# A change to a kernel

A Trainium2 kernel in raw Bass. Each change is traced through the code before it is run; then its result is given, and at the end why.

## The inputs

From the reference program:

~~~python
D_MODEL = 1024
BATCH = 1
SEQ = 256
DEPTH = 1
N_DIFF_HEADS = 4
DIFF_HEAD_DIM = 64
DIFF_V_DIM = 2 * DIFF_HEAD_DIM
DIFF_WIDTH = N_DIFF_HEADS * DIFF_V_DIM
N_MLSTM_HEADS = 4
MLSTM_QK_DIM = 64
MLSTM_V_DIM = 128
MLSTM_WIDTH = N_MLSTM_HEADS * MLSTM_V_DIM
MIX_WIDTH = DIFF_WIDTH + MLSTM_WIDTH
CONV_WIDTH = 4
CHUNK = 64
Q_BLOCK = 128
D_FF = 4 * D_MODEL
ROPE_THETA = 10000.0
EPS = 1e-6
IN_SIZES = (
    N_DIFF_HEADS * 2 * DIFF_HEAD_DIM,
    N_DIFF_HEADS * 2 * DIFF_HEAD_DIM,
    DIFF_WIDTH,
    N_MLSTM_HEADS * MLSTM_QK_DIM,
    N_MLSTM_HEADS * MLSTM_QK_DIM,
    MLSTM_WIDTH,
    MLSTM_WIDTH,
    N_MLSTM_HEADS,
    N_MLSTM_HEADS,
)
IN_WIDTH = sum(IN_SIZES)
IN_OFFSETS = tuple(int(o) for o in np.cumsum(IN_SIZES)[:-1])
CONV_CH = 2 * N_MLSTM_HEADS * MLSTM_QK_DIM
DEPTH_2 = 2
N_HEADS = 16
HEAD_DIM = D_MODEL // N_HEADS
ROPE_DIM = HEAD_DIM // 4
ROPE_THETA_2 = 500000.0
ATTN_SCALE = HEAD_DIM ** -0.5
N_DIL = len(DILATED_PAIRS)
BAND_BLOCK = 128
def setup_inputs(seed=0):
    out = dict(first_inputs(seed))
    for name, value in second_inputs(seed + 1).items():
        if name != "x":
            out[name + "_2"] = value
    return out
def setup_inputs(seed=0):
    import zlib
    import numpy as np
    out = dict(_drawn_inputs(seed))
    spreads = {}
    factors = {'conv_b': 5.146,
     'b_igate': 8.0,
     'lambda_q2': 5.863,
     'lambda_k2': 8.0,
     'a_q_norm_2': 5.524,
     'a_k_norm_2': 6.022,
     'b_q_norm_2': 7.272,
     'b_k_norm_2': 7.165,
     'ffn_conv_b_2': 8.0,
     'lambda_q1': 8.0,
     'lambda_k1': 8.0}
    for name, (base, spread) in spreads.items():
        noise = np.random.default_rng([zlib.crc32(name.encode()), seed]).standard_normal(out[name].shape)
        drawn = base * np.exp(spread * noise) if base else spread * noise
        out[name] = __import__('jax').numpy.asarray(drawn.astype(out[name].dtype))
    for name, factor in factors.items():
        out[name] = (out[name] * factor).astype(out[name].dtype)
    return out
~~~

## The kernel

This version passes the check below. Parts that the changes do not touch are left out, as marked.

~~~python
from contextlib import ExitStack, contextmanager
import numpy as np
import concourse.bass as bass
import concourse.mybir as mybir
F32 = mybir.dt.float32
F32R = mybir.dt.float32r
ALU = mybir.AluOpType
ACT = mybir.ActivationFunctionType
AX = mybir.AxisListType
P = 128
S = 256
TOK = S // P
D = 1024
KT = D // P
HD = 64
# ... lines 16 to 21 left out
VD = 128
# ... lines 23 to 27 left out
ROT = 16
# ... lines 29 to 50 left out
    for qt in range(TOK):
        tq = token_at[qt * P:(qt + 1) * P][:, None]
        own = token_at[qt * P:(qt + 1) * P][None, :]
        for g, ks in ((0, token_at[None, :]), (1, own), (2, own)):
# ... lines 55 to 91 left out
class Plan:
# ... lines 93 to 116 left out
    def at(self, s, key, k, i=0):
        per = s.per.get(key, 0) if s.trips > 1 else 0
        v = s.base.get(key, 0) + k
        return v if per == 0 else i * per + v
    def filled(self, s, name, i=0):
        bank, n = s.use[name]
        return self.at(s, ("bank", bank), n + 1, i)
    def free(self, s, name, i=0):
        bank, n = s.use[name]
        return self.at(s, ("bank", bank), n, i)
# ... lines 127 to 136 left out
def turn_stage(name, **more):
    return Stage(name, uses=[(f"h{j}", 4 + j) for j in range(4)], counts={"hiT": 8, **more})
def row_out_quarters():
    return [None] * 3 + ["r2"] + [None] * 3 + ["r3"]
def row_out_uses():
    return [("r0", 0), ("r2", 2), ("r1", 1), ("r3", 3)]
# ... lines 143 to 151 stand in the diff
        uses=[("dq0", 0), ("dq1", 1), ("gate_t", 7), ("dk0", 2), ("dk1", 3)]
        + [("mqk0", 4), ("mqk1", 5), ("mqk2", 6), ("mqk3", 7)]
        + [("dv0", 0), ("dv1", 1), ("gate_m", 4), ("qt0", 6), ("qt1", 7), ("mv0", 2), ("mv1", 3)]
        + [("kt0", 6), ("kt1", 7)],
        quarters=[None] * 3 + ["dq1"] + [None] * 3 + ["dk1"] + [None] * 3 + ["mqk3"]
        + [None] * 3 + ["dv1"] + [None] * 3 + ["mv1"],
        counts={"gates": 5, "lnf": 2, "gate_w": 2, "rot": 4, "cv": 4, "conv": 4, "ecv": 1, "mqk": 2, "dve_step": 12,
                "act_step": 2})
    uses = [("mo0", 4), ("mo1", 5)]
    for u in range(2 * NH1):
        uses += [(f"sA{u}", 0), (f"sB{u}", 1), (f"p{u}", 2), (f"o{u}", 3)]
    for h in range(NH1):
        uses += [(f"m{h}", 6), (f"ls{h}", 7)] + ([(f"lo{h - 1}", 6)] if h else [])
    mix = Stage("mix", uses=uses + [(f"lo{NH1 - 1}", 6)], quarters=[None] * 3 + ["mo1"],
                counts={"prob": 8, "pd": 8, "oms": 12, "wm": 4, "gated": 4, "orstd": 1, "osq": 3,
# ... lines 167 to 220 left out
def blocks_kernel(nc, ins, out, at_const, at_col, at_row):
    plan = make_plan()
    st = plan.stage
    at, filled, free = plan.at, plan.filled, plan.free
    with ExitStack() as ctx:
# ... lines 226 to 229 left out
        ps = ctx.enter_context(nc.psum_tensor("ps", [P, 8, 512], F32))
# ... lines 231 to 241 left out
        hid = sb("hid", [P, 4, S])
        qT = sb("qT", [P, 12, S])
        oT_hi = sb("oT_hi", [P, KT, S], F32R)
        oT_lo = sb("oT_lo", [P, KT, S], F32R)
        kT = sb("kT", [P, 12, S])
        vv = sb("vv", [P, TOK, 1536])
        sm = sb("sm", [P, 2, 512])
        prob = sb("prob", [P, 3, 512])
# ... lines 250 to 273 left out
        ident = const("ident")
        gm = xn[0:4, :, :].rearrange("p t (r s) -> p (t r) s", s=S)
        scaled = o_sb[:, 0, :].rearrange("p (f s) -> p f s", s=S)
        diag = o_sb[:, 1, 0:TOK * P].rearrange("p (t c) -> p t c", t=TOK)
        rbc = o_sb[:, 1, TOK * P:TOK * P + S]
        rope_r = o_sb[:, 1, 512:512 + 64 * TOK].rearrange("p (c t d) -> p c t d", c=2, t=TOK)
        pdf = qT[:, 8:11, :]
# ... lines 281 to 286 stand in the diff
                cell[name] = (sum(m for _, m in cell.values()), n)
            a, m = cell[name]
            return small[:, a:a + m]
        mqkT = kT[:, 4:8, :]
        turned_keys = prob
        lsm = hid[:].rearrange("p (a b) s -> p a (b s)", a=2)
        wmat = u32[:].rearrange("p (a s) -> p a s", a=2)
        def vm(tok):
            return vv[:, tok, 512:512 + 4 * 132].rearrange("p (h c) -> p h c", c=132)
        full = [sem(f"full{b}") for b in range(8)]
        drained = [sem(f"drained{b}") for b in range(8)]
        loaded = [sem(f"loaded{q}") for q in range(SLOTS)]
        hi_done = [sem(f"hi_done{q}") for q in range(SLOTS)]
        lo_done = [sem(f"lo_done{q}") for q in range(SLOTS)]
        used = [sem(f"used{q}") for q in range(SLOTS)]
        s = {n: sem(n) for n in (
# ... lines 303 to 309 stand in the diff
            return drained[stg.use[name][0]], filled(stg, name, i)
        def is_free(stg, name, i=0):
            return drained[stg.use[name][0]], free(stg, name, i)
        def bank(stg, name):
            return stg.use[name][0]
        def was_read(stg, n, i):
            by = stg.released[n]
            if isinstance(by, str):
                return is_full(stg, by, i)
# ... lines 319 to 321 left out
        def after_sum(name, rows_):
            return [[is_drained(st[name], f"{rows_}{2 * t + h}") for h in range(2)] for t in range(TOK)]
# ... lines 324 to 345 left out
        def _(sp):
# ... lines 347 to 360 left out
            def load_rows(stg, i, n0, nq, w, t0):
                for q in range(nq):
# ... lines 363 to 365 left out
                    r0 = (t0 + q) * P
# ... lines 367 to 419 left out
            for b, (t, h) in enumerate(((0, 0), (0, 1), (1, 0), (1, 1))):
                sp.wait_ge(*is_drained(st["ffn_b_tail"], f"acc{2 * t + h}"))
# ... lines 422 to 424 left out
        def units_a(hf):
            mask = const("mask_a", "p (t c) -> p t c", dict(t=TOK))
            for pr in range(4):
                for qt in range(TOK):
                    own = slice(qt * P, (qt + 1) * P)
                    yield dict(k=hf * 4 + pr, qt=qt, W=512, mask=mask[:, qt, :], residues=True,
                               scores=[(0, 256, pr, slice(0, S)), (256, 128, 4 + pr, own), (384, 128, 8 + pr, own)],
                               values=[(0, pr * P), (1, pr * P), (qt, 512 + pr * P), (qt, 1024 + pr * P)])
        def units_b(hf):
            mask = const("causal")
            for pr in range(4):
                for qt in range(TOK):
                    W = (qt + 1) * P
                    yield dict(k=hf * 4 + pr, qt=qt, W=W, mask=mask[:, 2 * P - W:2 * P], residues=False,
                               scores=[(0, W, pr, slice(0, W))], values=[(t, pr * P) for t in range(qt + 1)])
        def units_diff():
            for pr in range(NH1):
# ... lines 442 to 455 stand in the diff
            return 3 * g + 1
        @block.tensor
        def _(pe):
            def await_weights(stg, n, i):
                slot = plan.slot(stg, n)
# ... lines 461 to 466 left out
            def dense_rows(stg, i, n0, names, turned=None, tiles=range(KT), after=None, of=(aT_hi, aT_lo), ready=None):
                for k in tiles:
                    if ready:
                        pe.wait_ge(*ready[k])
                    q, kk = divmod(k, 2)
                    slot = await_weights(stg, n0 + q, i)
                    if turned and kk == 0:
                        pe.wait_ge(*is_drained(st[turned], f"h{q}"))
                    wh, wl = (w[:, slot, kk * 512:(kk + 1) * 512] for w in (w_hi, w_lo))
                    for t in range(TOK):
                        o = ps[:, bank(stg, names[t]), :]
                        if k == 0:
                            pe.wait_ge(*is_free(stg, names[t], i))
                        ah, al = (a[:, k, t * P:(t + 1) * P] for a in of)
                        pe.matmul(o, ah, wh, start=(k == 0), stop=False)
                        pe.matmul(o, ah, wl, start=False, stop=False)
                        last = pe.matmul(o, al, wh, start=False, stop=(k == KT - 1))
                        if k == KT - 1:
                            last.then_inc(full[bank(stg, names[t])], 1)
                    if kk == 1 and q < 3:
                        signal(stg, n0 + q, last)
                    if kk == 1 and after and q in after:
                        after[q]()
            def dense_cols(stg, i, n0, names, turned=None, after=None):
                for q in range(4):
                    slot = await_weights(stg, n0 + q, i)
                    if turned:
                        pe.wait_ge(*is_drained(st[turned], f"h{q}"))
                    for kk in range(2):
                        k = 2 * q + kk
                        for f in range(4):
# ... lines 498 to 500 left out
                            if k == 0:
                                pe.wait_ge(*is_free(stg, names[f], i))
# ... lines 503 to 505 left out
                            if k == KT - 1:
                                last.then_inc(full[bank(stg, names[f])], 1)
# ... lines 508 to 511 left out
            def last_rows(stg, n0, name, t, tiles=range(KT), of=(aT_hi, aT_lo)):
                b = bank(stg, name)
                o = ps[:, b, :]
                for k in tiles:
                    q, kk = divmod(k, 2)
                    slot = await_weights(stg, n0 + q, 0)
                    if k == 0:
                        pe.wait_ge(*is_free(stg, name))
# ... lines 520 to 524 left out
                    if k == KT - 1:
                        last.then_inc(full[b], 1)
                    elif t == TOK - 1 and kk == 1:
                        signal(stg, n0 + q, last)
            def last_down(stg, n0, tiles, t, h, release):
                for f in tiles:
# ... lines 531 to 538 left out
                    if end:
                        last.then_inc(full[2 * t + h], 1)
# ... lines 541 to 554 left out
            def turn(stg, src, order, t, ks):
                for k in ks:
                    b = bank(stg, f"h{k // 2}")
                    if t == 0 and k % 2 == 0:
                        pe.wait_ge(*is_free(stg, f"h{k // 2}"))
# ... lines 560 to 566 left out
                    if t == TOK - 1 and k % 2 == 1:
                        last.then_inc(full[b], 1)
            LOW, HIGH = range(KT // 2), range(KT // 2, KT)
            def turn_x(name, ready, t, ks, order=None):
                pe.wait_ge(*ready[t][ks[0] // (KT // 2)])
                turn(st[name], x, order, t, ks)
            def spread_scale(name):
                stg = st[name]
                pe.wait_ge(s["diag"], at(stg, "diag", 1))
                pe.wait_ge(*is_free(stg, "scale"))
# ... lines 577 to 579 left out
                last.then_inc(full[b], 1)
            def pick_scale(name):
                stg = st[name]
                pe.wait_ge(s["rstd"], at(stg, "rstd", 2))
                pe.wait_ge(*is_free(stg, "scale"))
                b = bank(stg, "scale")
# ... lines 586 to 590 left out
                last.then_inc(full[b], 1)
            def scores(stg, un, u):
                banks = [bank(stg, f"s{h}{u}") for h in "AB"]
                for h in "AB":
                    pe.wait_ge(*is_free(stg, f"s{h}{u}"))
                for j, (c, W, g, keys) in enumerate(un["scores"]):
                    for h in range(2):
                        r = slice(h * HD, (h + 1) * HD)
                        last = pe.matmul(ps[:, banks[h], c:c + W], qT[r, g, un["qt"] * P:(un["qt"] + 1) * P],
                                         kT[r, g, keys], start=True, stop=True)
                        if j == len(un["scores"]) - 1:
# ... lines 602 to 640 stand in the diff
                    b = bank(stg, names[h])
                    pe.wait_ge(*is_free(stg, names[h], i))
                    for j in range(2):
                        for t in range(TOK):
                            last = pe.transpose(ps[:, b, j * S + t * P:j * S + (t + 1) * P],
                                                src[:, t, (2 * h + j) * P:(2 * h + j + 1) * P], ident)
                    last.then_inc(full[b], 1)
            pe.wait_ge(s["ident_in"], 16)
            for ks in (LOW, HIGH):
                for t in range(TOK):
                    turn_x("norm_in1", in_ready, t, ks)
            S_ = st["in1"]
            dense_rows(S_, 0, 0, ("dq0", "dq1"), "norm_in1")
            pe.wait_ge(s["const_in"], 16)
            spread_scale("norm_in1")
            pe.wait_ge(s["gate_w"], at(S_, "gate_w", 2))
            pe.wait_ge(*is_free(S_, "gate_t"))
# ... lines 658 to 664 left out
            last.then_inc(full[7], 1)
# ... lines 666 to 669 left out
            pe.wait_ge(*is_free(S_, "gate_m"))
# ... lines 671 to 674 left out
            last.then_inc(full[4], 1)
# ... lines 676 to 682 left out
            for u in range(n + 3):
                if u == 0:
                    dense_rows(S_, 0, 0, ("mo0", "mo1"), tiles=MO_TILES[0])
                    for nm in ("qt0", "qt1", "kt0", "kt1", "dv0", "dv1"):
                        pe.wait_ge(*is_drained(st["in1"], nm))
                if u < n:
                    pr, qt, W = units[u]["head"], units[u]["tok"], units[u]["W"]
                    for c in range(2):
                        r = slice(c * HD, (c + 1) * HD)
                        pe.wait_ge(*is_free(S_, f"s{'AB'[c]}{u}"))
                        pe.matmul(ps[:, c, 0:W], qT[r, pr, qt * P:(qt + 1) * P], kT[r, pr, 0:W],
                                  start=True, stop=True).then_inc(full[c], 1)
                if u == 0:
                    pe.wait_ge(s["const_ready"], 1)
                    pe.wait_ge(s["mqk"], at(st["in1"], "mqk", 2))
                    for nm in ("mv0", "mv1"):
                        pe.wait_ge(*is_drained(st["in1"], nm))
                h, odd = divmod(u, 2)
                if h < NH1 and not odd:
                    pe.wait_ge(*is_free(S_, f"m{h}"))
                    pe.matmul(ps[:, 6, 0:S], sel[0:4, h, :], gm[0:4, 6, :], start=True, stop=True).then_inc(full[6], 1)
                    r0 = (h % 2) * HD
                    pe.wait_ge(*is_free(S_, f"ls{h}"))
                    kk, qq = mqkT[r0:r0 + HD, 2 + h // 2, :], mqkT[r0:r0 + HD, h // 2, :]
                    pe.matmul(ps[:, 7, 0:S], kk[:, 0:P], qq, start=True, stop=True)
                    pe.matmul(ps[:, 7, S:S + P], kk[:, P:S], qq[:, P:S], start=True, stop=True).then_inc(full[7], 1)
                if 1 <= u < len(MO_TILES):
                    dense_rows(S_, 0, 0, ("mo0", "mo1"), tiles=MO_TILES[u])
                if 2 <= u < n + 2:
                    v = u - 2
                    pe.wait_ge(*is_free(S_, f"p{v}"))
                    pe.wait_ge(s["pd"], at(S_, "pd", v + 1))
                    for t in range(units[v]["tiles"]):
                        last = pe.transpose(ps[:, 2, t * P:(t + 1) * P], pdf[:, v % 3, t * P:(t + 1) * P], ident)
                    last.then_inc(full[2], 1)
                if u >= 3:
                    v = u - 3
                    pe.wait_ge(*is_free(S_, f"o{v}"))
                    pe.wait_ge(*is_drained(S_, f"p{v}"))
# ... lines 722 to 724 left out
                    last.then_inc(full[3], 1)
                if h >= 1 and not odd and h <= NH1:
                    g = h - 1
                    pe.wait_ge(*is_free(S_, f"lo{g}"))
                    pe.wait_ge(*is_drained(S_, f"ls{g}"))
# ... lines 730 to 732 left out
                    pe.matmul(ps[:, 6, 256:385], w[:, 2 * P:3 * P], vm(1)[:, g, 0:129],
                              start=False, stop=True).then_inc(full[6], 1)
# ... lines 735 to 772 left out
            def project_heads(S_, groups, units, turned=None, after=None):
                for g in range(groups):
# ... lines 775 to 777 left out
                    elif turned:
                        dense_rows(S_, 0, n, (f"q{g}0", f"q{g}1"), turned, after=after)
                    else:
                        dense_rows(S_, 0, n, (f"q{g}0", f"q{g}1"), tiles=HIGH)
                    dense_rows(S_, 0, n + 4, (f"k{g}0", f"k{g}1"))
                    turn_heads(S_, (f"qt{g}0", f"qt{g}1"), 0, 4 * g + 2)
                    v = (f"v{g}0", f"v{g}1")
                    if g < groups - 1:
                        dense_rows(S_, 0, n + 8, v, tiles=range(KT - 1))
                        turn_heads(S_, (f"kt{g}0", f"kt{g}1"), 0, 4 * g + 4)
                        dense_rows(S_, 0, n + 8, v, tiles=[KT - 1])
                    else:
                        dense_rows(S_, 0, n + 8, v, tiles=range(KT - 3))
                        turn_heads(S_, (f"kt{g}0", f"kt{g}1"), 0, 4 * g + 4)
                        dense_rows(S_, 0, n + 8, v, tiles=[KT - 3])
                        for nm in (f"kt{g}0", f"kt{g}1"):
                            pe.wait_ge(*is_drained(S_, nm))
                        for u in range(2):
# ... lines 796 to 809 stand in the diff
                of = (oT_hi, oT_lo)
                dense_rows(stg, 0, 0, ("r0", "r2"), tiles=HIGH, of=of, ready=heads_ready([st[f"half_{tag}{n}"] for n in range(2)]))
                last_rows(stg, 4, "r1", 0, of=of)
                turn_x(name, ready, 0, LOW)
                turn_x(name, ready, 1, LOW)
                last_rows(stg, 4, "r3", 1, range(4), of)
                turn_x(name, ready, 0, HIGH)
                last_rows(stg, 4, "r3", 1, range(4, KT), of)
            def ffn(tag):
                name = f"norm_ffn_{tag}"
                ready = after_sum(f"out_{tag}", "r")
# ... lines 821 to 873 left out
        def _(act):
# ... lines 875 to 877 left out
            def split(stg, n, i=0):
# ... lines 879 to 883 left out
                act.activation(w_hi[:, slot, :], w_in[:, slot, :], ACT.Copy).then_inc(hi_done[slot], 1)
# ... lines 885 to 890 left out
            def turned(stg, gain, ks=range(KT)):
                for k in ks:
                    if k % 2 == 0:
                        act.wait_ge(*is_full(stg, f"h{k // 2}"))
                    g = 1.0 if gain is None else gain[:, k:k + 1]
                    o = ps[:, bank(stg, f"h{k // 2}"), (k % 2) * S:(k % 2 + 1) * S]
                    act.activation(aT_hi[:, k, :], o, ACT.Copy, scale=g).then_inc(s["hiT"], 1)
            LOW, HIGH = range(KT // 2), range(KT // 2, KT)
# ... lines 899 to 909 left out
            def keep_scale(stg):
                act.wait_ge(*is_full(stg, "scale"))
                b = bank(stg, "scale")
                act.activation(rbc[:], ps[:, b, 0:S], ACT.Copy).then_inc(drained[b], 1)
            def post_square(out_stage, rows_, t, h):
                n = 2 * t + h
                act.wait_ge(*is_full(out_stage, f"{rows_}{n}"))
# ... lines 917 to 924 left out
            def first_split(slot):
                act.wait_ge(loaded[slot], 16)
                act.activation(w_hi[:, slot, :], w_in[:, slot, :], ACT.Copy).then_inc(hi_done[slot], 1)
            def exps(stg, un, u):
                W = un["W"]
                for h in range(2):
                    act.wait_ge(*is_drained(stg, f"s{'AB'[h]}{u}"))
                    sc = score_ring[u % 3][:, h, 0:W]
                    act.activation(sc, sc, ACT.Exp, scale=-1.0, bias=stat(f"nmax{u % 2}", 2)[:, h:h + 1],
                                   accum_out=stat(f"den{u % 2}", 2)[:, h:h + 1]).then_inc(s["prob"], 1)
# ... lines 935 to 955 stand in the diff
                b = bank(stg, name)
                src = ps[:, b, :] if src is None else src
                act.activation(dst, src, ACT.Copy, scale=scale).then_inc(drained[b], 1)
            def evac_q(stg, name, i, j0, scale):
                act.wait_ge(*is_full(stg, name, i))
                b = bank(stg, name)
                v = ps[:, b, :].rearrange("p (j s) -> p j s", j=2)
                last = act.activation(qT[:, j0:j0 + 2, :], v, ACT.Copy, scale=scale)
                last.then_inc(drained[b], 1)
            def evac_k(stg, name, i, j0, scale):
                act.wait_ge(*is_full(stg, name, i))
                b = bank(stg, name)
                act.activation(kT[:, j0:j0 + 2, :], ps[:, b, :].rearrange("p (j s) -> p j s", j=2), ACT.Copy,
                               scale=scale).then_inc(drained[b], 1)
# ... lines 970 to 987 left out
            act.activation(gt_hi[:], gt_in[:], ACT.Copy).then_inc(s["gate_w"], 1)
            act.wait_ge(s["lam"], 1)
            act.activation(stat("elam", 2), stat("dots", 2), ACT.Exp).then_inc(s["lam"], 1)
# ... lines 991 to 1000 left out
            for f in range(4):
                act.wait_ge(*is_drained(S_, f"mqk{f}"))
# ... lines 1003 to 1007 left out
            act.wait_ge(*is_full(S_, "gate_m"))
            act.activation(atok[:, 0, :, :], ps[:, 4, 0:8].rearrange("p (t h) -> p t h", t=2), ACT.Copy)
            act.activation(atok[:, 1, :, :], ps[:, 4, 8:16].rearrange("p (t h) -> p t h", t=2), ACT.Exp,
                           scale=-1.0).then_inc(drained[4], 1)
# ... lines 1012 to 1027 left out
            for u in range(n + 3):
                if u < n:
                    act.wait_ge(*is_drained(S_, f"sB{u}"))
                    if u >= 3:
                        act.wait_ge(s["pd"], at(S_, "pd", u - 2))
                    W = units[u]["W"]
# ... lines 1034 to 1038 left out
                    last.then_inc(s["prob"], 1)
                h, odd = divmod(u, 2)
                if h < NH1 and not odd:
                    if h == 0:
                        act.wait_ge(*is_drained(st["in1"], "gate_m"))
                    act.wait_ge(*is_drained(S_, f"m{h}"))
                    if h >= 2:
                        act.wait_ge(*is_drained(S_, f"ls{h - 2}"))
# ... lines 1047 to 1050 left out
                if 2 <= u < n + 2:
                    v = u - 2
                    act.wait_ge(*is_full(S_, f"p{v}"))
                    if v >= 2:
                        act.wait_ge(*is_full(S_, f"o{v - 2}"))
                    W = units[v]["tiles"] * P
                    act.activation(pts[:, v % 2, 0:W], ps[:, 2, 0:W], ACT.Copy).then_inc(drained[2], 1)
                if u >= 3:
                    v = u - 3
                    un = units[v]
                    act.wait_ge(*is_full(S_, f"o{v}"))
                    act.activation(o_sb[:, un["tok"], un["head"] * P:(un["head"] + 1) * P], ps[:, 3, 0:P],
                                   ACT.Copy).then_inc(drained[3], 1)
                if u in MO_STEPS:
                    split(S_, MO_STEPS.index(u))
                if u in (MO_STEPS[-1] + 1, MO_STEPS[-1] + 2):
                    t = u - MO_STEPS[-1] - 1
                    act.wait_ge(*is_full(S_, f"mo{t}"))
                    act.wait_ge(s["rtok"], at(st["norm_in1"], "rtok", 1))
                    act.activation(sqb[:, t, :], ps[:, 4 + t, :], ACT.Exp, scale=stat("nrstd", 2)[:, t:t + 1])\
                        .then_inc(drained[4 + t], 1)
                    act.wait_ge(*is_drained(S_, f"mo{t}"))
# ... lines 1073 to 1104 left out
            def square_rows(stg, i, n, names):
# ... lines 1106 to 1109 left out
                act.activation(u32[:], hid[:].rearrange("p a b -> p (a b)"), ACT.Square).then_inc(s["u"], 1)
            def hidden_hi(stg, i, n, W=4 * S):
                act.wait_ge(s["u"], at(stg, "u", n, i))
                act.activation(u_hi[:, 0:W], u32[:, 0:W], ACT.Copy).then_inc(s["uhi"], 1)
# ... lines 1114 to 1131 left out
            def project_heads(S_, i, groups, layer, units):
                n = [0]
                nrm = st[f"norm_{'ab'[layer]}"]
                def head_norms(names):
                    if n[0] == 0:
                        act.wait_ge(s["rtok"], at(nrm, "rtok", 1))
                    for t in range(TOK):
                        act.wait_ge(*is_full(S_, names[t], i))
# ... lines 1140 to 1164 left out
            def ffn(tag, layer):
                W = 2 * S
                cw = col(f"cw2{tag}").rearrange("p (j c) -> p j c", c=16)
                def convolve(stg, i, names, j, n):
                    for f in range(4):
                        act.wait_ge(*is_drained(stg, names[f], i))
                        sc = cw[:, bass.ds(j, 1), 4 * f + 2:4 * f + 3].rearrange("p a b -> p (a b)")
                        bi = cw[:, bass.ds(j, 1), 4 * f + 3:4 * f + 4].rearrange("p a b -> p (a b)")
                        act.activation(hid[:, f, :], scaled[:, f, :], ACT.Identity, scale=sc, bias=bi).then_inc(s["cv"], 1)
# ... lines 1174 to 1224 left out
            def out_to_norm(tag):
                stg, nrm = st[f"out_{tag}"], st[f"norm_ffn_{tag}"]
# ... lines 1227 to 1232 left out
                turned(nrm, gain, LOW)
                splits(stg, [5, 6, 7])
                norm_square(ready, 1, 1)
                norm_rstd(nrm, 0)
                norm_rstd(nrm, 1)
                turned(nrm, gain, HIGH)
            for hf in range(2):
                S_ = st[f"half_a{hf}"]
                chain.enter(S_, 0)
                units = list(units_a(hf))
                project_heads(S_, 0, NG, 0, units)
                attention(S_, units)
                chain.leave()
            out_to_norm("a")
            ffn("a", 0)
            S_ = st["ffn_a_tail"]
            ready, nrm = after_sum(S_.name, "acc"), st["norm_b"]
            norm_square(ready, 0, 0)
            norm_square(ready, 1, 0)
            turned(nrm, col("g_b"), LOW)
# ... lines 1253 to 1255 left out
            norm_rstd(nrm, 0)
            norm_rstd(nrm, 1)
            turned(nrm, col("g_b"), HIGH)
            for hf in range(2):
                S_ = st[f"half_b{hf}"]
                chain.enter(S_, 0)
                units = list(units_b(hf))
                project_heads(S_, 0, 1, 1, units)
                attention(S_, units)
                chain.leave()
            out_to_norm("b")
            ffn("b", 1)
        @block.gpsimd
        def _(pool):
            for t in range(TOK):
                last = pool.memset(vm(t)[:, :, VD:VD + 1], 1.0)
            last.then_inc(s["const_ready"], 1)
            S_ = st["mix"]
            for t in range(TOK):
                pool.wait_ge(s["sig"], at(S_, "sig", t + 1))
            for g in range(NH1):
# ... lines 1277 to 1293 stand in the diff
            link = chain.link
            def split(stg, n, i=0):
                if stg.q0 + n + SLOTS >= plan.nq:
                    return
                slot = plan.slot(stg, n)
                dve.wait_ge(hi_done[slot], plan.turn(stg, n, i, SLOTS) + 1)
                dve.tensor_tensor(w_lo[:, slot, :], w_in[:, slot, :], w_hi[:, slot, :].bitcast(F32),
                                  ALU.subtract).then_inc(lo_done[slot], 1)
# ... lines 1302 to 1304 left out
            def turned(stg, gain, ks=range(KT)):
                for k in ks:
# ... lines 1307 to 1309 left out
                    b = bank(stg, f"h{k // 2}")
# ... lines 1311 to 1313 left out
                    if k % 2 == 1:
                        ins_.then_inc(drained[b], 1)
            LOW, HIGH = range(KT // 2), range(KT // 2, KT)
# ... lines 1317 to 1326 left out
            def token_scale(stg, src):
                dve.tensor_copy(stat("rtok", 2), src)
                dve.tensor_scalar(stat("rtok8", 2), src, HD ** -0.5, None, ALU.mult).then_inc(s["rtok"], 1)
                dve.wait_ge(s["rtok"], at(stg, "rtok", 1))
            def post_keep(out_stage, rows_, gain, t, h):
# ... lines 1332 to 1334 left out
                dve.tensor_tensor(xn[:, t, sl], ps[:, b, :], gain[:, sl], ALU.mult).then_inc(drained[b], 1)
# ... lines 1336 to 1340 left out
            def post_add(stg, out_stage, rows_, t):
                dve.wait_ge(s["prstd"], at(stg, "prstd", t + 1))
                for h in range(2):
                    sl = slice(h * 512, (h + 1) * 512)
                    dve.wait_ge(*is_drained(out_stage, f"{rows_}{2 * t + h}"))
                    dve.scalar_tensor_tensor(out=x[:, t, sl], in0=xn[:, t, sl], scalar=stat("prstd", 2)[:, t:t + 1],
                                             in1=x[:, t, sl], op0=ALU.mult, op1=ALU.add).then_inc(s["x_new"], 1)
            def sum_half(out_stage, rows_, t, h):
                b = 2 * t + h
                sl = slice(h * 512, (h + 1) * 512)
                dve.wait_ge(*is_full(out_stage, f"{rows_}{b}"))
                dve.tensor_tensor(x[:, t, sl], ps[:, b, :], x[:, t, sl], ALU.add).then_inc(drained[b], 1)
            def first_split(slot):
                dve.wait_ge(hi_done[slot], 1)
                dve.tensor_tensor(w_lo[:, slot, :], w_in[:, slot, :], w_hi[:, slot, :].bitcast(F32),
                                  ALU.subtract).then_inc(lo_done[slot], 1)
            def maxima(stg, un, u):
                W = un["W"]
                if u >= 3:
                    dve.wait_ge(*is_full(stg, f"pB{u - 3}"))
                for h in range(2):
                    b = bank(stg, f"s{'AB'[h]}{u}")
                    dve.wait_ge(*is_full(stg, f"s{'AB'[h]}{u}"))
                    dve.sem_inc(s["unit"], 1)
                    dve.tensor_tensor_reduce(
                        out=score_ring[u % 3][:, h, 0:W], in0=ps[:, b, 0:W], in1=un["mask"], scale=1.0, scalar=BIG,
                        op0=ALU.add, op1=ALU.min, accum_out=stat(f"nmax{u % 2}", 2)[:, h:h + 1])\
                        .then_inc(drained[b], 1)
            def attention(stg, units):
                n = len(units)
# ... lines 1371 to 1394 stand in the diff
                j = un["tok"] * 8 + un["head"]
                if v >= 2:
                    dve.wait_ge(s["oms"], at(st["mix"], "oms", counted[v - 2]))
                dve.tensor_tensor_reduce(out=rt[:, v % 2, :], in0=o, in1=o, scale=1.0 / VD, scalar=0.0, op0=ALU.mult,
                                         op1=ALU.add, accum_out=stat("oms", 16)[:, j:j + 1]).then_inc(s["oms"], 1)
# ... lines 1400 to 1405 left out
            turned(nrm, col("g_mix"), LOW)
# ... lines 1407 to 1413 left out
            dve.wait_ge(s["gate_w"], 1)
            dve.tensor_tensor(gt_lo[:], gt_in[:], gt_hi[:].bitcast(F32), ALU.subtract).then_inc(s["gate_w"], 1)
# ... lines 1416 to 1419 left out
            dve.tensor_scalar(stat("nrstd", 2), stat("rstd", 2), -1.0, None, ALU.mult).then_inc(s["rtok"], 1)
            dve.wait_ge(s["rows_in"], 16)
            lam = row("lambda").rearrange("p (v d) -> p v d", v=4)
# ... lines 1423 to 1426 left out
            last.then_inc(s["lam"], 1)
# ... lines 1428 to 1437 left out
            dve.wait_ge(s["lam"], 2)
# ... lines 1439 to 1444 left out
            def rotate_full(names, t, dst):
                dve.wait_ge(*is_full(S_, names[t]))
# ... lines 1447 to 1456 left out
                dve.tensor_tensor(w[:, :, 1, :], v[:, :, 0, :], sin.broadcast_to([P, 8, 32]), ALU.mult)\
                    .then_inc(drained[b], 1)
                dve.wait_ge(drained[b], filled(S_, names[t]))
# ... lines 1460 to 1465 left out
            dve.wait_ge(*is_full(S_, "gate_t"))
            dve.wait_ge(*is_drained(st["norm_in1"], "scale"))
            link(dve.tensor_tensor(gi, ps[0:4, 7, 0:S], rbc[0:4, :], ALU.mult))
            dve.tensor_tensor(gm[0:4, 7, :], ps[0:4, 7, S:2 * S], rbc[0:4, :], ALU.mult).then_inc(drained[7], 1)
            dve.wait_ge(*is_drained(S_, "gate_t"))
# ... lines 1471 to 1473 left out
            dve.tensor_tensor(gm[0:4, 1, :], gm[0:4, 0, :], gm[0:4, 6, :], ALU.subtract).then_inc(s["gates"], 1)
# ... lines 1475 to 1488 left out
            for f in range(4):
                dve.wait_ge(*is_full(S_, f"mqk{f}"))
                dve.tensor_tensor(scaled[:, f, :], ps[:, 4 + f, 0:S], rbc[:], ALU.mult).then_inc(drained[4 + f], 1)
# ... lines 1492 to 1513 left out
            def mlstm_head(g):
                dve.wait_ge(*is_full(S_, f"lo{g}"))
                v = ps[:, 6, :].rearrange("p (t c) -> p t c", t=2)
                den = v[:, :, VD:VD + 1]
# ... lines 1518 to 1538 left out
            for u in range(n + 4):
                if u < n:
                    W = units[u]["W"]
# ... lines 1542 to 1545 left out
                        dve.sem_inc(s["unit"], 1)
# ... lines 1547 to 1559 left out
                if 1 <= u <= n:
                    v = u - 1
                    r = stat(f"rden{v % 2}", 2)
                    W = units[v]["W"]
# ... lines 1564 to 1639 left out
            def project_heads(S_, i, groups, layer, units):
                n = [0]
                def head_norms(names, which, j):
                    for t in range(TOK):
# ... lines 1644 to 1656 left out
                        r1, r2 = (rt[:, c, :].rearrange("p (h d) -> p h d", d=ROT) for c in range(2))
# ... lines 1658 to 1680 left out
            def ffn(tag):
                W = 2 * S
# ... lines 1683 to 1803 left out
def lay_out(inputs):
# ... lines 1805 to 1808 left out
    unit = {n: np.asarray(v) for n, v in inputs.items()}
# ... lines 1810 to 1839 left out
    return packed, at_col, np.ascontiguousarray(np.concatenate(list(rows.values()))[None], dtype=np.float32), at_row
# ... lines 1841 to 1860 left out
~~~

## The check

Each version is built for the chip and then run in the instruction-level simulator with its race detector on. The run must end, and the outputs must be finite and agree with the reference within bounds. A version can fail by a data race, a semaphore race, a deadlock, NaN or inf, wrong values, a read of memory that it has not written, or a refusal by the build. The simulator fills memory that was never written with NaN and refuses most reads of bytes that still belong to an earlier tile.

## Change 1, to the kernel above

~~~diff
--- before.py
+++ after.py
@@ -143,9 +143,11 @@
 def attention_uses(n):
     out = []
     for u in range(n):
-        out += [(f"sA{u}", 2 * (u % 2)), (f"sB{u}", 2 * (u % 2) + 1), (f"pA{u}", 4), (f"pB{u}", 5), (f"o{u}", 6 + u % 2)]
+        out += [(f"sA{u}", 2 * (u % 2)), (f"sB{u}", 2 * (u % 2) + 1), (f"pA{u}", 4), (f"pB{u}", 5)]
+        if u % 2:
+            out.append((f"o{u // 2}", 6 + u // 2 % 2))
     return out
-ATTENTION_COUNTS = {"prob": 16, "rd": 8, "pn": 16, "ohi": 8}
+ATTENTION_COUNTS = {"prob": 16, "rd": 8, "bc": 4, "ohi": 4, "olo": 4}
 def make_plan():
     in1 = Stage(
         "in1",
@@ -281,6 +283,10 @@
         gi = qT[0:4, 11, :]
         score_ring = (sm[:], xq[:], sqb[:])
         turned_ring = (prob[:, 0:2, :], pts[:])
+        pdf = qT[:, 8:11, :]
+        gi = qT[0:4, 11, :]
+        sums_over = [hid[:, j, :] for j in range(2)]
+        headed = [hid[:, 2 + j, :] for j in range(2)]
         cell = {}
         def stat(name, n=1):
             if name not in cell:
@@ -303,7 +309,7 @@
             "x_in0", "x_in1", "ident_in", "cols_in", "const_in", "rows_in", "gate_in", "stored", "ln_norm", "ln_post", "hiT", "mh", "ms", "rstd", "diag", "rtok", "conv", "act_step", "dve_step",
             "gates", "lnf", "rot", "cv", "ecv", "mqk", "sig", "gated", "prob", "pd", "oms", "wm",
             "orstd", "osq", "sq", "ms8", "rs8", "silu", "u", "uhi", "ulo", "msq", "pms", "prstd", "x_new",
-            "lam", "const_ready", "gate_w", "unit", "rd", "pn", "ohi")}
+            "lam", "const_ready", "gate_w", "unit", "rd", "bc", "ohi", "olo")}
         def is_full(stg, name, i=0):
             return full[stg.use[name][0]], filled(stg, name, i)
         def is_drained(stg, name, i=0):
@@ -442,14 +448,11 @@
                 for qt in range(TOK):
                     yield dict(tok=qt, head=pr, W=(qt + 1) * P, tiles=qt + 1,
                                values=[(t, vv[:, t, pr * P:(pr + 1) * P]) for t in range(qt + 1)])
-        def heads_of(psum, un):
-            o = psum[:, 0:P]
-            return o.rearrange("p (r s c) -> p r s c", s=4, c=16) if un["residues"] else o
         def heads_to(a, un):
-            v, qt = a[:, un["k"], :], un["qt"]
-            if un["residues"]:
-                return v.rearrange("p (c s r) -> p r s c", s=4, r=4)[:, 2 * qt:2 * qt + 2, :, :]
-            return v[:, qt * P:(qt + 1) * P]
+            v = a[:, un["k"], :]
+            return v.rearrange("p (c s r) -> p r s c", s=4, r=4) if un["residues"] else v
+        def heads_from(a, un):
+            return a.rearrange("p (r s c) -> p r s c", s=4, c=16) if un["residues"] else a
         MO_TILES = ((0, 1, 2), (3,), (4,), (5,), (6,), (7,))
         MO_STEPS = tuple(u for q in range(4) for u, tiles in enumerate(MO_TILES) if 2 * q + 1 in tiles)
         def oms_at_head(g):
@@ -602,39 +605,48 @@
                             last.then_inc(full[banks[h]], 1)
             def attention(stg, units, v_names, behind):
                 n = len(units)
-                for u in range(2, n + 3):
+                for u in range(2, n + 2):
                     if u < n:
                         scores(stg, units[u], u)
-                    if 2 <= u < n + 2:
-                        v = u - 2
+                    if u <= n:
+                        v = u - 1
                         for h in range(2):
                             b = bank(stg, f"p{'AB'[h]}{v}")
                             pe.wait_ge(*is_free(stg, f"p{'AB'[h]}{v}"))
-                            pe.wait_ge(s["pn"], at(stg, "pn", 2 * v + h + 1))
+                            pe.wait_ge(s["prob"], at(stg, "prob", 2 * v + h + 1))
                             for t in range(len(units[v]["values"])):
                                 last = pe.transpose(ps[:, b, t * P:(t + 1) * P],
                                                     score_ring[v % 3][:, h, t * P:(t + 1) * P], ident)
                             last.then_inc(full[b], 1)
-                    if u >= 3:
-                        v = u - 3
-                        b = bank(stg, f"o{v}")
-                        pe.wait_ge(*is_free(stg, f"o{v}"))
+                    if u >= 2:
+                        v = u - 2
+                        j, qt = divmod(v, 2)
+                        b = bank(stg, f"o{j}")
+                        if qt == 0:
+                            pe.wait_ge(*is_free(stg, f"o{j}"))
                         for h in "AB":
                             pe.wait_ge(*is_drained(stg, f"p{h}{v}"))
                         if v == 0:
                             for nm in v_names:
                                 pe.wait_ge(*is_drained(stg, nm))
                         values = units[v]["values"]
-                        for j, (t, c) in enumerate(values):
+                        for m, (t, c) in enumerate(values):
                             for h in range(2):
-                                last = pe.matmul(ps[h * HD:(h + 1) * HD, b, 0:P], vv[:, t, c + h * HD:c + (h + 1) * HD],
-                                                 turned_ring[v % 2][:, h, j * P:(j + 1) * P],
-                                                 start=(j == 0), stop=(j == len(values) - 1))
-                        last.then_inc(full[b], 1)
+                                pe.matmul(ps[h * HD:(h + 1) * HD, b, qt * P:(qt + 1) * P],
+                                          vv[:, t, c + h * HD:c + (h + 1) * HD],
+                                          turned_ring[v % 2][:, h, m * P:(m + 1) * P],
+                                          start=(m == 0), stop=(m == len(values) - 1))
+                        pe.wait_ge(s["rd"], at(stg, "rd", v + 1))
+                        for h in range(2):
+                            last = pe.matmul(ps[h * HD:(h + 1) * HD, b, S + qt * P:S + (qt + 1) * P],
+                                             stat(f"rden{v % 3}", 2)[:, h:h + 1].broadcast_to([P, HD]), ident,
+                                             start=True, stop=True)
+                        if qt == 1:
+                            last.then_inc(full[b], 1)
                     if u in behind:
                         behind[u]()
             def heads_ready(halves):
-                return [is_drained(halves[k // 4], f"o{2 * (k % 4) + 1}") for k in range(KT)]
+                return [(s["olo"], at(halves[k // 4], "olo", k % 4 + 1)) for k in range(KT)]
             def turn_heads(stg, names, i, n_rot, src=xq):
                 pe.wait_ge(s["rot"], at(stg, "rot", n_rot, i))
                 for h in range(2):
@@ -796,14 +808,10 @@
                             scores(S_, units[u], u)
                             dense_rows(S_, 0, n + 8, v, tiles=[KT - 2 + u])
             def next_queries(stg):
-                def tiles(ks):
-                    return lambda: dense_rows(stg, 0, 0, ("q00", "q01"), tiles=ks)
-                return {8: tiles((0, 1)), 9: tiles((2, 3))}
+                return {8: lambda: dense_rows(stg, 0, 0, ("q00", "q01"), tiles=LOW)}
             def first_out(tag):
-                def tiles(ks):
-                    return lambda: dense_rows(st[f"out_{tag}"], 0, 0, ("r0", "r2"), tiles=ks, of=(oT_hi, oT_lo),
-                                              ready=heads_ready([st[f"half_{tag}{n}"] for n in range(2)]))
-                return {8: tiles((0, 1)), 9: tiles((2, 3))}
+                return {8: lambda: dense_rows(st[f"out_{tag}"], 0, 0, ("r0", "r2"), tiles=LOW, of=(oT_hi, oT_lo),
+                                              ready=heads_ready([st[f"half_{tag}{n}"] for n in range(2)]))}
             def project_out(tag):
                 stg, name = st[f"out_{tag}"], f"norm_ffn_{tag}"
                 ready = after_sum(f"out_{tag}", "r")
@@ -935,21 +943,23 @@
             def attention(stg, units):
                 n = len(units)
                 for u in range(1, n + 3):
-                    if 2 <= u < n + 2:
-                        v = u - 2
+                    if u < n:
+                        exps(stg, units[u], u)
+                    if u <= n:
+                        v = u - 1
                         W = len(units[v]["values"]) * P
                         b = bank(stg, f"pA{v}")
                         act.wait_ge(*is_full(stg, f"pA{v}"))
-                        if v >= 2:
-                            act.wait_ge(*is_full(stg, f"o{v - 2}"))
                         act.activation(turned_ring[v % 2][:, 0, 0:W], ps[:, b, 0:W], ACT.Copy).then_inc(drained[b], 1)
-                    if u < n:
-                        exps(stg, units[u], u)
-                    if u >= 3:
-                        v = u - 3
-                        b = bank(stg, f"o{v}")
-                        act.wait_ge(*is_full(stg, f"o{v}"))
-                        act.activation(heads_to(oT_hi, units[v]), heads_of(ps[:, b, :], units[v]), ACT.Copy)\
+                    if u >= 3 and u % 2:
+                        j = (u - 3) // 2
+                        act.wait_ge(*is_full(stg, f"o{j}"))
+                        act.activation(sums_over[j % 2], ps[:, bank(stg, f"o{j}"), S:2 * S], ACT.Copy)\
+                            .then_inc(s["bc"], 1)
+                    if u >= 4 and u % 2 == 0:
+                        j = (u - 4) // 2
+                        act.wait_ge(*is_drained(stg, f"o{j}"))
+                        act.activation(heads_to(oT_hi, units[2 * j]), heads_from(headed[j % 2], units[2 * j]), ACT.Copy)\
                             .then_inc(s["ohi"], 1)
             def evac_v(stg, name, i, dst, scale, src=None):
                 act.wait_ge(*is_full(stg, name, i))
@@ -1277,17 +1287,16 @@
                 pool.wait_ge(s["oms"], at(S_, "oms", oms_at_head(g)))
                 o = o_sb[:, :, 512 + g * P:512 + (g + 1) * P]
                 pool.tensor_tensor(o, o, sqb[:, :, g * P:(g + 1) * P], ALU.mult).then_inc(s["gated"], 1)
-            def normalise(stg, units):
-                for u, un in enumerate(units):
-                    pool.wait_ge(s["rd"], at(stg, "rd", u + 1))
-                    for h in range(2):
-                        p_ = score_ring[u % 3][:, h, 0:un["W"]]
-                        pool.tensor_scalar(p_, p_, stat(f"rden{u % 2}", 2)[:, h:h + 1], None, ALU.mult)\
-                            .then_inc(s["pn"], 1)
+            def low_parts(stg, units):
+                for j in range(3):
+                    un = units[2 * j]
+                    pool.wait_ge(s["ohi"], at(stg, "ohi", j + 1))
+                    pool.tensor_tensor(heads_to(oT_lo, un), heads_from(headed[j % 2], un),
+                                       heads_to(oT_hi, un).bitcast(F32), ALU.subtract).then_inc(s["olo"], 1)
             for hf in range(2):
-                normalise(st[f"half_a{hf}"], units_a(hf))
+                low_parts(st[f"half_a{hf}"], list(units_a(hf)))
             for hf in range(2):
-                normalise(st[f"half_b{hf}"], units_b(hf))
+                low_parts(st[f"half_b{hf}"], list(units_b(hf)))
         @block.vector
         def _(dve):
             chain = Chain(dve, "dve_step")
@@ -1371,24 +1380,27 @@
                 for u in range(1, n + 3):
                     if 2 <= u < n:
                         maxima(stg, units[u], u)
-                    if 1 <= u <= n:
+                    if u <= n:
                         v = u - 1
-                        dve.wait_ge(s["prob"], at(stg, "prob", 2 * v + 2))
-                        dve.reciprocal(stat(f"rden{v % 2}", 2), stat(f"den{v % 2}", 2)).then_inc(s["rd"], 1)
-                    if 2 <= u < n + 2:
-                        v = u - 2
                         W = len(units[v]["values"]) * P
                         b = bank(stg, f"pB{v}")
+                        dve.wait_ge(s["prob"], at(stg, "prob", 2 * v + 2))
+                        dve.reciprocal(stat(f"rden{v % 3}", 2), stat(f"den{v % 2}", 2)).then_inc(s["rd"], 1)
                         dve.wait_ge(*is_full(stg, f"pB{v}"))
-                        if v >= 2:
-                            dve.wait_ge(*is_full(stg, f"o{v - 2}"))
                         dve.tensor_copy(turned_ring[v % 2][:, 1, 0:W], ps[:, b, 0:W]).then_inc(drained[b], 1)
-                    if u >= 3:
-                        v = u - 3
-                        b = bank(stg, f"o{v}")
-                        dve.wait_ge(s["ohi"], at(stg, "ohi", v + 1))
-                        dve.tensor_tensor(heads_to(oT_lo, units[v]), heads_of(ps[:, b, :], units[v]),
-                                          heads_to(oT_hi, units[v]).bitcast(F32), ALU.subtract).then_inc(drained[b], 1)
+                    if u >= 3 and u % 2:
+                        j = (u - 3) // 2
+                        b = bank(stg, f"o{j}")
+                        dve.wait_ge(s["bc"], at(stg, "bc", j + 1))
+                        if j >= 2:
+                            dve.wait_ge(s["olo"], at(stg, "olo", j - 1))
+                        dve.tensor_tensor(headed[j % 2], ps[:, b, 0:S], sums_over[j % 2], ALU.mult)\
+                            .then_inc(drained[b], 1)
+                un = units[n - 2]
+                dve.wait_ge(s["ohi"], at(stg, "ohi", n // 2))
+                dve.wait_ge(s["olo"], at(stg, "olo", n // 2 - 1))
+                dve.tensor_tensor(heads_to(oT_lo, un), heads_from(headed[(n // 2 - 1) % 2], un),
+                                  heads_to(oT_hi, un).bitcast(F32), ALU.subtract).then_inc(s["olo"], 1)
             def sum_square(un, v, counted):
                 dve.wait_ge(*is_drained(st["mix"], f"o{v}"))
                 o = o_sb[:, un["tok"], un["head"] * P:(un["head"] + 1) * P]
~~~

### Trace

1. Hunks in order.
   - `attention_uses`: one `o` use per pair of units, `o{u // 2}` on bank 6 or 7; `pA{u}` and `pB{u}` stay on banks 4 and 5, one per unit. The counts drop `pn`, add `bc` 4 and `olo` 4, and cut `ohi` to 4.
   - New views: `sums_over` and `headed` over `hid[:, 0..3, :]`; `pdf` and `gi` are repeated.
   - Semaphores: `pn` out, `bc` and `olo` in.
   - `heads_to` covers a full 256-token row; `heads_from` replaces `heads_of`.
   - PE `attention`: the loop becomes `range(2, n + 2)`, transposes use `v = u - 1`, values use `v = u - 2`, and a broadcast matmul of `rden{v % 3}` lands in columns 256..511 of the `o` bank.
   - `heads_ready` waits on `olo`.
   - `next_queries` and `first_out` have key 8 only.
   - ACT: `exps` comes first, then the `pA{u-1}` copy, `sums_over`, and `oT_hi`.
   - Pool: `low_parts` replaces `normalise`, for j = 0..2.
   - DVE: reciprocal and `pB{u-1}` copy, the multiply into `headed`, and a final `olo`.

2. Counts, with n = 8 (four pairs by TOK = 2). `o0..o3` are four uses. `bc` increments at u = 3, 5, 7, 9, so 4. `ohi` increments at u = 4, 6, 8, 10, so 4. `olo` is 3 from Pool and 1 from DVE, so 4. `rd` is v = 0..7, so 8. All agree with the constants.

3. New operands. Pool touches `hid`, `oT_hi` and `oT_lo`, all SBUF, as its lack of a PSUM port requires. Each multiply has one PSUM input, `ps[:, b, 0:S]`; `sums_over` is SBUF. The broadcast matmul contracts 128 partitions of `rden` against `ident`, giving 64 by 128 in which column c holds `rden[c]`: the right factor. A third cell, `rden2`, takes two more columns of `small`, whose size is in a left-out line.

4. Do the groups in an `o` bank destroy each other's sums? The Trainium skill's PSUM page says `first_mm` clears bits over bank and quadrants but not data. The h = 0 group uses partitions 0..63 and h = 1 uses 64..127, different quadrants. Each value group finishes before the broadcast matmul starts on that quadrant, so finished data stays.

5. `turned_ring` lost the wait on `o{v-2}`. Is slot v % 2 overwritten while being read? PE reads it for v-2 in iteration u = v, and transposes v in iteration v+1. ACT and DVE write only after `is_full(pA{v})` or `is_full(pB{v})`. The skill's TensorE page states that MATMULs complete in program order, so the increment follows the read.

6. Can reciprocal v overwrite `rden{v % 3}` still needed for v-3? PE reads it in iteration v-1. DVE has already waited for full `pB{v-1}`, raised in PE iteration v, before it issues reciprocal v. That wait covers the read.

7. `headed[j % 2]`: for j = 2 DVE waits `olo >= 1`, for j = 3 `olo >= 2`; each `olo` increment follows the corresponding `ohi`, so both readers are finished. `sums_over[0]` is rewritten by ACT at u = 7, after its wait for drained `o0` at u = 4. The last DVE `olo` waits for the three Pool increments, keeping one increment order.

8. Now the PE trips by hand. In `project_heads`, `for u in range(2)` emits `scores` for units 0 and 1 plus a dense tile each; no transpose is there. Then `attention` begins:
   - u = 2: `scores(2)`; the condition `if u <= n` holds, `v = u - 1` = 1, so it prepares `pA1` and `pB1`; values use v = 0.
   - u = 5: `scores(5)`, transposes 4, values 3.
   - u = 8: no scores, transposes 7, values 6.
   - u = 9: no transpose, values 7.

   The transposes therefore cover v = 1..7. Who fills `pA0` and `pB0`?

9. The old loop had `v = u - 2` at u = 2, so it transposed v = 0 on its first trip. The new index moved by one, while the loop start stayed at 2. Could an omitted line supply the missing transpose? The omitted lines are unchanged, and in the passing version the loop itself filled `pA0` once; another filling elsewhere would have added an extra increment to `full[4]`. The diff adds no trip u = 1 on PE and nothing to `project_heads`. So `pA0` and `pB0` have no producer.

10. Values on the semaphores. Let B be the count of uses of bank 4 before `pA0` in `half_a0`. `filled` for `pA0` is B+1 and `free` for `pA1` is also B+1, as `n + 1` and `n` in `Plan` give.
   - PE at u = 2: after `scores(2)`, `pe.wait_ge(*is_free(stg, "pA1"))` needs `drained[4] >= B+1`.
   - ACT at u = 1: after `exps(1)`, `act.wait_ge(*is_full(stg, "pA0"))` needs `full[4] >= B+1`. Only its following copy would add the next `drained[4]`.
   - The only coming increment of `full[4]` is PE's transpose of v = 1, behind PE's blocked wait.

   Thus PE waits for ACT and ACT waits for PE.

11. DVE at u = 1: `prob >= 2` is met, so the reciprocal of v = 0 runs, and then it waits on full `pB0`, which needs `full[5]`. PE would raise that only after passing `pA1`. DVE stops too, before `maxima(2)`. Pool waits for `ohi >= 1`, which no engine will reach.

12. Can `scores(2)` block first? Its banks 0 and 1 are drained by the maxima of unit 0, issued before attention; either way PE cannot go past the `pA1` wait. `exps(1)` needs the maxima of unit 1, also before this loop. None of these gives an escape.

13. Does another fault come sooner? The new accesses to `hid`, `headed`, `olo` and the broadcast matmul all sit behind the stop. Reciprocal 0 writes `rden0` before it, and waits that DVE has passed since then cover the mix stage's work on it. The printed lines show no build rule broken; the size of `small` is unseen and two columns are little.

14. Ranking: the missing transpose of unit 0 is certain on every schedule, in the first half stage of layer a. The remaining handshakes looked at are sound, so nothing competes with it. The forecast is a deadlock among PE, ACT and DVE over `pA0`, `pB0` and `pA1`.

Verdict before the run: it deadlocks (chance of passing: 3 in 100).

### Result

The version deadlocked.

~~~text
DeadlockException: Deadlock detected!
simulate(): machine quiescent with 31 timeline(s) still parked — deadlock:
  core 0 I-2753: parked on SemWait { wait: SyncWait { sync_type: semaphore, id: 112, ant_name: Some("drained4"), wait_mode: sem_ge_imm, wait_value: Some(19), wait_reg: None }, receive_overhead_ns: 12 }
  core 0 I-319: parked on SemWait { wait: SyncWait { sync_type: semaphore, id: 124, ant_name: Some("lo_done0"), wait_mode: sem_ge_imm, wait_value: Some(35), wait_reg: None }, receive_overhead_ns: 0 }
  core 0 I-7043: parked on SemWait { wait: SyncWait { sync_type: semaphore, id: 104, ant_name: Some("full4"), wait_mode: sem_ge_imm, wait_value: Some(19), wait_reg: None }, receive_overhead_ns: 8 }
[cut]
~~~

## Trying a fix

Step 10 found it: `drained4` >= 19 is PE's `is_free(stg, "pA1")`, and `full4` >= 19 is ACT's `is_full(stg, "pA0")`, so B = 18. Unit 0 needs a PE trip at `u = 1`, which must not repeat `scores` for unit 1, already issued in `project_heads`.

~~~diff
--- before.py
+++ after.py
@@ -606,6 +606,6 @@
             def attention(stg, units, v_names, behind):
                 n = len(units)
-                for u in range(2, n + 2):
-                    if u < n:
+                for u in range(1, n + 2):
+                    if 2 <= u < n:
                         scores(stg, units[u], u)
                     if u <= n:
~~~

The trip at `u = 1` raises `full4` and `full5` for unit 0, so ACT and DVE copy them and PE can pass `pA1`. Transposes now cover units 0 to 7, while scores and values keep their counts. The risk is behind the old stop: `hid` now holds sums and heads, and left-out head-norm lines may use it; the shared `o` banks are also untested. The printed handshakes look ordered, so passing is more likely than not. Chance of passing: 77 in 100.

The patched version passed the check.

The pass confirms that unit 0's transpose was what was missing and that the accesses to `hid` and the shared `o` banks hold in the simulator; the patched version was not run on a chip. The patch cures the fault and gives up no part of the change. "Needs a PE trip at `u = 1`" is too strong: the same transposes placed after the two `scores` calls in `project_heads` would also fill `pA0` and `pB0`.

## Why change 1 failed

The deciding rule comes from the code: every counted fill needs a producer that does not itself wait for that fill's consumer. `attention_uses` still counts a fill of banks 4 and 5 for each unit, and ACT and DVE still consume each one. Before the change, the loop's first trip, u = 2 with `v = u - 2`, supplied unit 0. A chip would hang as well, because its engines wait on the same semaphores (not run).

The trace in hindsight. The forecast was right, and by the real cause. Steps 8 to 10 decided it, and they hold. Step 9's doubt, whether an omitted line fills `pA0`, is settled by the parked waits and by the patched version, which passes once the loop fills it. Step 12 rested on left-out lines for the early `maxima` calls, and step 11's `prob >= 2` rests on an `exps(0)` call that is not printed. Step 13's size of `small` is not printed; the version reached simulation, so the build accepted it. The handshakes of steps 5 to 7 lie behind the stop; the failing run did not exercise them, but the patched version ran through them and passed.

To carry over. When a software-pipelined loop's unit index shifts by one, recompute the first and last unit each engine handles, and check that every use counted in the plan is filled exactly once, by an instruction that does not itself wait behind that use's consumer.
